# A change to a kernel

A Trainium2 kernel in Tile for eight cores. Each change is traced through the code before it is run; then its result is given, and at the end why.

## The inputs

From the reference program:

~~~python
D_MODEL = 1024
BATCH = 1
SEQ = 1024
DEPTH = 1
GRID_W = 64
CTX_LEN = 256
N_DIR = 2
N_BRANCH = 2
EPS = 1e-6
LRU_WIDTH = 1024
LRU_HEADS = 16
LRU_HEAD_DIM = LRU_WIDTH // LRU_HEADS
LRU_CONV = 4
LRU_C = 8.0
SSD_INNER = 2 * D_MODEL
SSD_HEAD_DIM = 64
SSD_HEADS = SSD_INNER // SSD_HEAD_DIM
SSD_GROUPS = 4
SSD_STATE = 128
SSD_CONV = 4
SSD_CHUNK = 128
SSD_CONV_DIM = SSD_INNER + 2 * SSD_GROUPS * SSD_STATE
FFN_DIM = 2816
FFN_CONV = 3
IN_SIZES = (LRU_WIDTH, LRU_WIDTH, SSD_INNER, SSD_CONV_DIM, N_DIR * SSD_HEADS, N_BRANCH * D_MODEL)
IN_DIM = 2 * LRU_WIDTH + SSD_INNER + SSD_CONV_DIM + N_DIR * SSD_HEADS + N_BRANCH * D_MODEL
kernel_name = "hybrid_rglru_ssd_convffn_dit"
~~~

## The kernel

This version passes the check below. Parts that the changes do not touch are left out, as marked.

~~~python
import concourse.bass as bass
from concourse import mybir
F32 = mybir.dt.float32
BF = mybir.dt.bfloat16
AF = mybir.ActivationFunctionType
OP = mybir.AluOpType
EPS = 1e-6
ALL = ("core_a", "core_b", "hbm")
GROUPS = [list(range(8))]
def input_shard_spec():
    return {
        "ada_w": (None, None, ALL),
        "ada_b": (None, ALL),
        "lru_conv_w": (None, None, ALL),
        "lru_conv_b": (None, ALL),
        "lru_wa": (None, None, ALL, None, None),
        "lru_ba": (None, None, ALL),
        "lru_wx": (None, None, ALL, None, None),
        "lru_bx": (None, None, ALL),
        "lru_lambda": (None, None, ALL),
        "ssd_dt_bias": (None, None, ALL),
        "ssd_a_log": (None, None, ALL),
# ... lines 23 to 26 left out
def kernel(tc, ins, outs):
    nc = tc.nc
    V, S, G, T, D = nc.vector, nc.scalar, nc.gpsimd, nc.tensor, nc.sync
    out = outs[0]
    pid = D.partition_id()
    const = tc.alloc_tile_pool(name="const", bufs=1)
    psp = tc.alloc_tile_pool(name="ps", bufs=8, space=bass.MemoryType.PSUM)
    def bank(shape, dt=F32, nm="bank"):
        return psp.tile(shape, dt, name=nm, tag="bank")
    def ct(shape, dt, nm, pool=None):
        return (pool or const).tile(shape, dt, name=nm, tag=nm)
    def memset(eng, ap, v):
        eng.memset(ap, v)
    w_ssdproj = const.tile([128, 16, 1024], BF, name="w_ssdproj", tag="w32")
    xown = ct([128, 1024], BF, "xown")
    fw_row = ct([128, 1024], BF, "fw_row")
    hpool = tc.alloc_tile_pool(name="hpool", bufs=1, side="right")
    hT = ct([128, 8, 1280], BF, "hT", hpool)
    NW = 1288
    W = ct([128, 8, NW], BF, "W", hpool)
    front = tc.alloc_tile_pool(name="front", bufs=1)
# ... lines 48 to 50 left out
    D.dma_start(out=pa[0:8, :], in_=ins["c"][0, :].rearrange("(k p) -> k p", p=128))
    S.dma_start(out=pa[8:16, :], in_=ins["c_ctx"][:].rearrange("(k p) -> k p", p=128))
    D.dma_start(out=pa[16:22, :], in_=ins["ada_b"][0, :].rearrange("(k p) -> k p", p=128))
    S.dma_start(out=pa[22:30, :], in_=ins["norm_mix_w"][0, :].rearrange("(k p) -> k p", p=128))
    for kk in range(0, 8, 4):
        D.dma_start(out=ada[:, kk:kk + 4, :], in_=ins["ada_w"][0, kk * 128:(kk + 4) * 128, :].rearrange("(k p) c -> p k c", p=128))
    xst = []
    for i in range(5):
        xt = front.tile([128, 2, 1024], BF, name="xst", tag="xst", bufs=5)
        src = ins["ctx"][0] if i == 0 else ins["x"][0, (i - 1) * 256:i * 256, :]
        S.dma_start(out=xt[:], in_=src.rearrange("(i p) c -> p i c", p=128))
        xst += [xt[:, 0, :], xt[:, 1, :]]
    ZX, ZB = 4096, 6144
    g4 = pid // 2
    CXS, CB, CC, CLX, CZ, CLG, CGT, CDT = 0, 256, 384, 512, 640, 896, 1024, 1280
    w_in = ins["w_in"]
    def ldw(c0, off, n):
        D.dma_start(out=W[:, :, c0:c0 + n], in_=w_in[0, :, bass.ds(off, n)].rearrange("(k p) c -> p k c", p=128))
    ldw(CDT, pid * 4 + 7168, 4)
# ... lines 70 to 76 left out
    NPB = 96
    pb = ct([NPB, 128], BF, "pb")
    V.memset(pb[:], 0.0)
    rows = []
    def ldrow(src, n):
        r = len(rows)
        rows.extend([0] * n)
        D.dma_start(out=pb[r:r + n, 0:src.shape[-1]], in_=src)
        return r
    scw = ins["ssd_conv_w"]
    scb = ins["ssd_conv_b"]
    R_LCW = ldrow(ins["lru_conv_w"][0], 4)
    R_XCW = ldrow(scw[0, :, bass.ds(pid * 256, 128)], 4)
# ... lines 90 to 92 left out
    R_LCB = ldrow(ins["lru_conv_b"][0:1, :], 1)
    R_BCB = ldrow(scb[0:1, bass.ds(g4 * 128 + 2048, 128)], 1)
    R_CCB = ldrow(scb[0:1, bass.ds(g4 * 128 + 2560, 128)], 1)
    R_BA = ldrow(ins["lru_ba"][0], 2)
    R_BX = ldrow(ins["lru_bx"][0], 2)
    R_LAM = ldrow(ins["lru_lambda"][0], 2)
    R_SNW = ldrow(ins["ssd_norm_w"][0, :].rearrange("(k p) -> k p", p=128), 16)
    R_NFW = ldrow(ins["norm_ffn_w"][0, :].rearrange("(k p) -> k p", p=128), 8)
    fcw = ins["ffn_conv_w"][0].rearrange("a b c -> (a b) c")
    R_FCW = ldrow(fcw[:, 0:128], 9)
    ldrow(fcw[:, 128:256], 9)
    ldrow(fcw[:, 256:352], 9)
    R_FCB = ldrow(ins["ffn_conv_b"][0:1, 0:128], 1)
# ... lines 106 to 110 left out
    D.dma_start(out=dtb[:], in_=ins["ssd_dt_bias"][0].rearrange("a b -> (a b)").partition_broadcast(128))
    D.dma_start(out=alog[:], in_=ins["ssd_a_log"][0].rearrange("a b -> (a b)").partition_broadcast(128))
    dsk = ct([128, 4], BF, "dsk")
    D.dma_start(out=dsk[:], in_=ins["ssd_d"][0].partition_broadcast(128))
    brow = ct([128, 384], BF, "brow")
    V.memset(brow[:], 0.0)
    D.dma_start(out=brow[0:1, 0:256], in_=scb[0:1, bass.ds(pid * 256, 256)])
    D.dma_start(out=brow[0:1, 256:384], in_=scb[0:1, bass.ds(g4 * 128 + 2048, 128)])
    wg = ct([128, 2, 2, 128], BF, "wg")
    V.memset(wg[:], 0.0)
    for gi, nm in enumerate(("lru_wa", "lru_wx")):
# ... lines 122 to 125 left out
    D.dma_start(out=w_ssdproj[:], in_=ins["ssd_proj"][0].rearrange("(k p) c -> p k c", p=128))
    D.dma_start(out=xown[:], in_=ins["x"][0, bass.ds(pid * 128, 128), :])
    D.dma_start(out=fw_row[:], in_=ins["final_norm_w"][:].partition_broadcast(128))
    ident = ct([128, 128], BF, "ident")
    V.memset(ident[:], 0.0)
    G.affine_select(out=ident[:], in_=ident[:], compare_op=OP.not_equal, fill=1.0, base=0, pattern=[[-1, 128]], channel_multiplier=1)
# ... lines 132 to 134 left out
    G.affine_select(out=U32[:], in_=ones32[:], compare_op=OP.is_ge, fill=0.0, base=0, pattern=[[1, 128]], channel_multiplier=-1)
    L32 = ct([128, 128], F32, "L32")
    G.affine_select(out=L32[:], in_=ones32[:], compare_op=OP.is_ge, fill=0.0, base=0, pattern=[[-1, 128]], channel_multiplier=1)
    NEG = -1e30
    mask = ct([128, 2, 4, 128], BF, "mask")
    V.memset(mask[:], 0.0)
    G.affine_select(out=mask[:, 0], in_=mask[:, 0], compare_op=OP.is_ge, fill=NEG, base=0, pattern=[[0, 4], [1, 128]], channel_multiplier=-1)
    G.affine_select(out=mask[:, 1], in_=mask[:, 1], compare_op=OP.is_ge, fill=NEG, base=0, pattern=[[0, 4], [-1, 128]], channel_multiplier=1)
    sel = ct([128, 8, 128], BF, "sel")
    V.memset(sel[:], 0.0)
    for sp in range(3):
        G.affine_select(out=sel[:], in_=sel[:], compare_op=OP.not_equal, fill=1.0, base=-8 * sp, pattern=[[-1, 8], [0, 128]], channel_multiplier=1)
# ... lines 147 to 149 left out
    onesc = ct([128, 1], BF, "onesc")
    V.memset(onesc[:], 1.0)
    nhalf = ct([128, 16], F32, "nhalf")
    V.memset(nhalf[:], -0.5)
    def rsqrt_mean(dst, ssq, n, tmp):
        G.tensor_scalar(tmp, ssq, 1.0 / n, EPS, OP.mult, OP.add)
        G.tensor_tensor(dst, tmp, nhalf[:, 0:ssq.shape[1]], OP.pow)
    ET = mybir.EngineType
# ... lines 158 to 174 left out
    def sumsq(i):
        junk = front.tile([128, 1024], BF, name="junkA", bufs=1)
        S.activation(junk[:], xst[i], AF.Square, accum_out=ssq[:, i:i + 1])
    xns, tps = {}, {}
    def xscale(i):
        rsqrt_mean(rstd[:, i:i + 2], ssq[:, i:i + 2], 1024.0, rtmp[:, i:i + 2])
        for j in (i, i + 1):
            xns[j] = front.tile([128, 1024], BF, name="xn", bufs=3)
            V.tensor_scalar(xns[j][:], xst[j], rstd[:, j:j + 1], None, OP.mult)
    def xtrans(j):
        tps[j] = bank([128, 8, 128], BF)
        for k in range(8):
            T.transpose(tps[j][:, k, :], xns[j][:, k * 128:(k + 1) * 128], ident[:])
    def xevac(j):
        V.tensor_copy(hT[:, :, j * 128:(j + 1) * 128], tps[j][:])
    AB = ct([128, 4, 8], F32, "AB")
    def modx(half):
        sl = slice(256 + half * 512, 768 + half * 512)
        for k in range(8):
            V.tensor_scalar(hT[:, k, sl], hT[:, k, sl], AB[:, 0, k:k + 1], AB[:, 2, k:k + 1], OP.mult, OP.add)
# ... lines 195 to 201 left out
    with tc.collective(replica_groups=GROUPS, shared_outs=[mods[:]], sems=1) as cc:
        inc = cc.remote_dma_broadcast_einops(mods[:], mods_mine[:], remote_sem=cc.sems[0], repeat="R p f -> S p R f")
# ... lines 204 to 206 left out
        for i in range(2, 6, 2):
# ... lines 208 to 213 left out
            sumsq(i + 3)
        cc.wait_inc(cc.sems[0], inc, acquire=[mods[:]])
    xscale(6)
    xevac(4)
# ... lines 218 to 238 left out
    grow = ct([128, 2, 1024], BF, "grow")
    AB2 = ct([128, 2, 8], F32, "AB2")
    gtA = ct([128, 8, 256], BF, "gtA")
    ylA = ct([128, 8, 128], BF, "ylA")
    gA = ct([128, 8, 2, 128], BF, "gA")
    def a2a(dst, src, pattern):
        with tc.collective(replica_groups=GROUPS, shared_outs=[dst], sems=1) as cc:
            inc = cc.remote_dma_broadcast_einops(dst, src, remote_sem=cc.sems[0], rearrange=pattern)
            cc.wait_inc(cc.sems[0], inc, acquire=[dst])
    front.release()
    mix = tc.alloc_tile_pool(name="mix", bufs=1, reuse_waits="tile")
    wk = tc.alloc_tile_pool(name="wk", bufs=2, reuse_waits="tile")
    pe_order = tc.manual_schedule(engines={ET.PE})
# ... lines 252 to 257 left out
    def gt_tile(i):
        ps = bank([128, 264])
        for k in range(8):
            T.matmul(ps[:], hT[:, k, i * 128:(i + 1) * 128], W[:, k, CGT:CGT + 264], start=(k == 0), stop=(k == 7))
        gf = wk.tile([128, 256], F32, name="gf", tag="e0")
        S.activation(gf[:], ps[:, 0:256], AF.Tanh, scale=0.5)
        V.tensor_scalar(gt[:, i - 2, :], gf[:], 0.5, 0.5, OP.mult, OP.add)
        V.tensor_tensor(v4(xr)[:, :, i, :], ps[:, 256:264].rearrange("p (d h) -> p d h", d=2), dtb2, OP.add)
# ... lines 266 to 273 left out
    SEG = [(0, 256, 2), (256, 512, 262), (768, 512, 774)]
    xp = ct([128, 5, 1288], BF, "xp", mix)
    for c0 in (0, 258):
        G.memset(xp[:, :, c0:c0 + (2 if c0 == 0 else 4)], 0.0)
    G.memset(xp[:, :, 1286:1288], 0.0)
    ev = [0]
    def evac(dst, src):
        ev[0] += 1
        if ev[0] % 2:
            S.copy(dst, src)
        else:
            V.tensor_copy(dst, src)
    def proj1(col, si, seg, fn):
        t0, n, dst = seg
        ps = bank([128, 512])
        for k in range(8):
            T.matmul(ps[:, 0:n], W[:, k, col:col + 128], hT[:, k, t0:t0 + n], start=(k == 0), stop=(k == 7))
        fn(si, ps, n, dst)
    def proj(m, col):
        for si, seg in enumerate(SEG if m != 3 else SEG[1:]):
            proj1(col, si, seg, lambda si, ps, n, dst: evac(xp[:, m, dst:dst + n], ps[:, 0:n]))
# ... lines 295 to 308 left out
    pbT = ct([128, NPB], F32, "pbT")
    V.tensor_copy(pbT[:], pb_ps[:])
    NDG = 20
# ... lines 312 to 328 left out
    for t0, n, dst in SEG:
        ps = bank([128, 512])
# ... lines 331 to 335 left out
    hh = ct([128, 2, 1280], BF, "hh", mix)
    for d in range(2):
        tr = mix.tile([128, 1280], F32, name="tr")
        ti = mix.tile([128, 1280], BF, name="ti")
        for t0, n, dst in SEG:
# ... lines 341 to 346 left out
        av = mix.tile([128, 1280], F32, name="av")
        th = mix.tile([128, 1280], F32, name="th")
# ... lines 349 to 353 left out
        bq = mix.tile([128, 1280], BF, name="bq")
        S.activation(bq[:], th[:], AF.Sqrt)
        V.scalar_tensor_tensor(ti[:], ti[:], 1.0, u[:], OP.add, OP.mult)
        iu = bq
        V.tensor_tensor(iu[:], ti[:], bq[:], OP.mult)
        if d == 0:
            V.tensor_tensor_scan(hh[:, 0, :], av[:], iu[:], 0.0, OP.mult, OP.add)
        else:
            V.tensor_tensor_scan(hh[:, 1, 0:256][:, ::-1], av[:, 0:256][:, ::-1], iu[:, 0:256][:, ::-1], 0.0, OP.mult, OP.add)
            V.tensor_tensor_scan(hh[:, 1, 256:1280][:, ::-1], av[:, 256:1280][:, ::-1], iu[:, 256:1280][:, ::-1], hh[:, 1, 0:1], OP.mult, OP.add)
        if d == 0:
            proj1(CXS, 0, SEG[2], lambda si, ps, n, dst: evac(xp[:, 0, dst:dst + n], ps[:, 0:n]))
            cs_ps = bank([128, 160])
            T.matmul(cs_ps[:, 0:40], U32[:], da[:, 0:40], start=True, stop=True)
            T.matmul(cs_ps[:, 40:80], L32[:], da[:, 40:80], start=True, stop=True)
            T.matmul(cs_ps[:, 80:160], ones32[:], da[:], start=True, stop=True)
            cs, tot, wst, etot, lmc = sm("cs"), sm("tot"), sm("wst"), sm("etot"), sm("lmc")
            V.tensor_copy(cs[:], cs_ps[:, 0:80])
            S.activation(etot[:], cs_ps[:, 80:160], AF.Exp)
            V.tensor_tensor(tot[:], cs_ps[:, 80:160], cs[:], OP.subtract)
            S.activation(wst[:], tot[:], AF.Exp)
            V.tensor_tensor(wst[:], wst[:], dtt[:], OP.mult)
            V.tensor_tensor(lmc[:], ldt[:], cs[:], OP.subtract)
            spl = ct([128, 8, 24], BF, "spl", mix)
            rv = cs[:].rearrange("p (d i h) -> p d i h", d=2, i=10)[:, :, 2:10, :]
            for sp in range(3):
                sv = spl[:, :, sp * 8:(sp + 1) * 8].rearrange("p c (d h) -> p d c h", d=2)
                for dd in range(2):
                    V.tensor_copy(sv[:, dd], rv[:, dd])
                    if sp < 2:
                        V.tensor_tensor(rv[:, dd], rv[:, dd], sv[:, dd], OP.subtract)
            csT = ct([128, 1024], BF, "csT", mix)
            G.memset(csT[:], 0.0)
    proj(1, CXS + 128)
    tq = bank([24, 1024], BF)
    for c in range(8):
        T.transpose(tq[:, c * 128:(c + 1) * 128], spl[:, c, :], ident[:])
    V.tensor_copy(csT[0:24, :], tq[:])
    xB = ct([128, 10, 384], BF, "xB", mix)
    for i in range(10):
        base = 2 + i * 128 if i < 2 else 262 + (i - 2) * 128
        ps = bank([128, 384])
        T.matmul(ps[:], onesr[:], brow[:], start=True, stop=False, skip_group_check=True)
        for m in range(3):
            for j in range(4):
                T.matmul(ps[:, m * 128:(m + 1) * 128], xp[:, m, base + j - 2:base + j + 126], diag[:, 4 + m * 4 + j, :], start=False, stop=(j == 3), skip_group_check=True)
        S.activation(xB[:, i, :], ps[:], AF.Silu)
    proj(3, CC)
    v4e = v4(etot)
    v4w = v4(wst)
    prev = [mix.tile([128, 8, 256], BF, name="prev%d" % d, tag=("tr", "th")[d]) for d in range(2)]
    xsv = xB[:, :, 0:256].rearrange("p i (h q) -> p i h q", h=4)
    orders = [list(range(10)), [1, 0] + list(range(9, 1, -1))]
    st = [None, None]
    def state_step(n):
        for d in range(2):
            i = orders[d][n]
            if i >= 2:
                S.copy(prev[d][:, i - 2, :], st[d][:])
            if n == 9:
                continue
            xw = wk.tile([128, 4, 64], BF, name="xw%d" % d, bufs=3)
            (V if d == 0 else G).tensor_tensor(xw[:], xsv[:, i], v4w[:, d, i, :].unsqueeze(2).to_broadcast([128, 4, 64]), OP.mult)
            ps = bank([128, 256])
            T.matmul(ps[:], xB[:, i, 256:384], xw[:].rearrange("p h q -> p (h q)"), start=True, stop=True)
            new = wk.tile([128, 256], F32, name="st%d" % d)
            if st[d] is None:
                V.tensor_copy(new[:], ps[:])
            else:
                V.tensor_tensor(new[:].rearrange("p (h q) -> p h q", h=4), st[d][:].rearrange("p (h q) -> p h q", h=4), v4e[:, d, i, :].unsqueeze(2).to_broadcast([128, 4, 64]), OP.mult)
                V.tensor_tensor(new[:], new[:], ps[:], OP.add)
            st[d] = new
    BT = ct([128, 2, 1024], BF, "BT", mix)
    zs = ct([128, 2, 1024], BF, "zs", mix)
    glg = ct([128, 1024], BF, "glg", mix)
    cbs = ct([128, 8, 128], BF, "cbs", mix)
    def btq(q, half):
        ps = bank([128, 512])
        base = 262 + half * 512
        for j in range(4):
            T.matmul(ps[:], diag[:, 4 + (2 + q) * 4 + j, :], xp[:, 2 + q, base + j - 2:base + j + 510], start=(j == 0), stop=(j == 3))
        rb = (R_BCB, R_CCB)[q]
        S.activation(BT[:, q, half * 512:(half + 1) * 512], ps[:], AF.Silu, bias=pbT[:, rb:rb + 1])
    def cbh(half):
        ps = bank([128, 4, 128])
        for c in range(4):
            cc_ = half * 4 + c
            T.matmul(ps[:, c, :], BT[:, 0, cc_ * 128:(cc_ + 1) * 128], BT[:, 1, cc_ * 128:(cc_ + 1) * 128], start=True, stop=True)
        V.tensor_copy(cbs[:, half * 4:(half + 1) * 4, :], ps[:])
    def zproj(t, half):
        proj1(CZ + t * 128, half, SEG[1 + half], lambda si, ps, n, dst: S.activation(zs[:, t, si * 512:(si + 1) * 512], ps[:], AF.Silu))
    def lgproj(half):
        proj1(CLG, half, SEG[1 + half], lambda si, ps, n, dst: V.tensor_copy(glg[:, si * 512:(si + 1) * 512], ps[:]))
    dI = ct([128, 4, 128], BF, "dI", mix)
    V.tensor_tensor(dI[:], ident[:].unsqueeze(1).to_broadcast([128, 4, 128]), dsk[:].unsqueeze(2).to_broadcast([128, 4, 128]), OP.mult)
    gg = ct([128, 2, 1024], BF, "gg", mix)
    blocks = [(half, pr) for half in range(2) for pr in range(2)]
    MC = {}
    def ssd_args(b):
        half, pr = blocks[b]
        hsl = slice(half * 512, (half + 1) * 512)
        for hq in range(2):
            h = pr * 2 + hq
            es = []
            for d in range(2):
                dh = d * 4 + h
                ps = bank([128, 512])
                T.matmul(ps[:], sel[:, dh, :], csT[:, hsl], start=True, stop=True)
                cst = wk.tile([128, 4, 128], BF, name="cst%d%d" % (hq, d))
                cf = cst[:].rearrange("p c l -> p (c l)")
                S.activation(cf, ps[:], AF.Exp)
                V.tensor_tensor(cf, BT[:, 1, hsl], cf, OP.mult)
                MC[b, "c", hq, d] = cst
                ps2 = bank([128, 512])
                T.matmul(ps2[:], ident[:], mask[:, d].rearrange("p c l -> p (c l)"), start=True, stop=False)
                T.matmul(ps2[:], sel[:, dh, :], csT[:, hsl], start=False, stop=True)
                e = wk.tile([128, 512], BF, name="e%d" % d)
                for c in range(4):
                    col = d * 40 + (2 + half * 4 + c) * 4 + h
                    S.activation(e[:, c * 128:(c + 1) * 128], ps2[:, c * 128:(c + 1) * 128], AF.Exp, bias=lmc[:, col:col + 1])
                es.append(e)
            mt = wk.tile([128, 4, 128], BF, name="mt%d" % hq)
            mf = mt[:].rearrange("p c l -> p (c l)")
            V.tensor_tensor(mf, es[0][:], es[1][:], OP.add)
            V.tensor_tensor(mf, mf, cbs[:, half * 4:(half + 1) * 4, :].rearrange("p c l -> p (c l)"), OP.mult)
            V.tensor_tensor(mt[:], mt[:], dI[:, h, :].unsqueeze(1).to_broadcast([128, 4, 128]), OP.add)
            MC[b, "m", hq] = mt
    def ssd_y(b):
        half, pr = blocks[b]
        yp = bank([128, 4, 128])
        for c in range(4):
            cc_ = half * 4 + c
            for hq in range(2):
                o = yp[hq * 64:(hq + 1) * 64, c, :]
                hc = (pr * 2 + hq) * 64
                T.matmul(o, xB[:, 2 + cc_, hc:hc + 64], MC[b, "m", hq][:, c, :], start=True, stop=False, skip_group_check=True)
                for d in range(2):
                    T.matmul(o, prev[d][:, cc_, hc:hc + 64], MC[b, "c", hq, d][:, c, :], start=False, stop=(d == 1), skip_group_check=True)
        V.tensor_tensor(gg[:, pr, half * 512:(half + 1) * 512], yp[:].rearrange("p c l -> p (c l)"), zs[:, pr, half * 512:(half + 1) * 512], OP.mult)
    fill = [lambda: btq(0, 0), lambda: btq(1, 0), lambda: btq(0, 1), lambda: btq(1, 1), lambda: cbh(0), lambda: (cbh(1), zproj(0, 0)), lambda: zproj(0, 1), lambda: zproj(1, 0), lambda: zproj(1, 1), lambda: lgproj(0)]
    for n in range(10):
        state_step(n)
        fill[n]()
    ssd_args(0)
    lgproj(1)
    hpool.release()
    r1 = tc.alloc_tile_pool(name="r1", bufs=1, side="right", reuse_waits="tile")
    w_lruproj = r1.tile([128, 8, 1024], BF, name="w_lruproj", tag="w16")
    w_out = ct([128, 8, 1024], BF, "w_outt", r1)
    D.dma_start(out=w_lruproj[:], in_=ins["lru_proj"][0].rearrange("(k p) c -> p k c", p=128))
    D.dma_start(out=w_out[:], in_=ins["w_out"][0].rearrange("(k p) c -> p k c", p=128))
    ssd_args(1)
    ssd_y(0)
    ssd_args(2)
    ssd_y(1)
    ssd_args(3)
    ssd_y(2)
    ssd_y(3)
    S.activation(glg[:], glg[:], AF.Gelu_apprx_tanh)
    yl = ct([128, 1024], BF, "yl", mix)
    ysum = hh[:, 0, 256:1280]
    V.tensor_tensor(ysum, hh[:, 0, 256:1280], hh[:, 1, 256:1280], OP.add)
    V.tensor_tensor(yl[:], ysum, glg[:], OP.mult)
    fdiag = ct([128, 27, 128], BF, "fdiag", r1)
    for k in range(16):
        V.tensor_scalar(w_ssdproj[:, k, :], w_ssdproj[:, k, :], pbT[:, R_SNW + k:R_SNW + k + 1], None, OP.mult)
    for i in range(27):
        V.tensor_scalar(fdiag[:, i, :], ident[:], pbT[:, R_FCW + i:R_FCW + i + 1], None, OP.mult)
    for q, base in ((0, 16), (1, 40)):
        gb_ = mix.tile([128, 8, 128], BF, name="gbc", tag="ti")
        V.tensor_copy(gb_[:], m48[:, base:base + 8, 0].unsqueeze(2).to_broadcast([128, 8, 128]))
        for half in range(2):
            ps = bank([128, 512])
            for k in range(4):
                T.matmul(ps[:, k * 128:(k + 1) * 128], gb_[:, half * 4 + k, :], ident[:], start=True, stop=True)
            V.tensor_copy(grow[:, q, half * 512:(half + 1) * 512], ps[:])
    pe_order.__exit__(None, None, None)
    a2a(ylA[:], yl[:].rearrange("p (s f) -> p s f", s=8), "R p S f -> S p R f")
    a2a(gA[:], gg[:].rearrange("p t (s f) -> p t s f", s=8), "R p t S f -> S p R t f")
    wk.release()
    mix.release()
    late = tc.alloc_tile_pool(name="late", bufs=1)
    wl = tc.alloc_tile_pool(name="wl", bufs=2)
    w_up = ct([128, 8, 704], BF, "w_up", late)
    D.dma_start(out=w_up[:, :, 0:352], in_=ins["ffn_w_up"][0, :, bass.ds(pid * 352, 352)].rearrange("(k p) c -> p k c", p=128))
    D.dma_start(out=w_up[:, :, 352:704], in_=ins["ffn_w_up"][0, :, bass.ds(pid * 352 + 2816, 352)].rearrange("(k p) c -> p k c", p=128))
    upad = ct([128, 3, 18, 66], BF, "upad", late)
    G.memset(upad[:], 0.0)
    gsq = ct([128, 8, 2, 128], BF, "gsq", late)
    S.activation(gsq[:], gA[:], AF.Square)
    sq_ps = bank([128, 4])
    for r in range(8):
        for t in range(2):
            T.matmul(sq_ps[:, r // 2:r // 2 + 1], gsq[:, r, t, :], onesc[:], start=(r % 2 == 0 and t == 0), stop=(r % 2 == 1 and t == 1))
    gss = ct([128, 4], F32, "gss", late)
    gtm = ct([128, 4], F32, "gtm", late)
    grs = ct([128, 4], F32, "grs", late)
    V.tensor_copy(gss[:], sq_ps[:])
    rsqrt_mean(grs[:], gss[:], 512.0, gtm[:])
    mm = ct([128, 1024], F32, "mm", late)
    acc = ct([128, 1024], F32, "acc", late)
    for half in range(2):
        hs = slice(half * 512, (half + 1) * 512)
        ps = bank([128, 512])
        for r in range(8):
            T.matmul(ps[:], ylA[:, r, :], w_lruproj[:, r, hs], start=(r == 0), stop=(r == 7))
        V.tensor_tensor(mm[:, hs].rearrange("p (r f) -> p r f", r=4), ps[:].rearrange("p (r f) -> p r f", r=4), gtA[:, half * 4:(half + 1) * 4, 0:128], OP.mult)
    for g in range(4):
        for half in range(2):
            hs = slice(half * 512, (half + 1) * 512)
            ps = bank([128, 512])
            for n in range(4):
                r, t = g * 2 + n // 2, n % 2
                T.matmul(ps[:], gA[:, r, t, :], w_ssdproj[:, r * 2 + t, hs], start=(n == 0), stop=(n == 3))
            if g == 0:
                V.tensor_scalar(acc[:, hs], ps[:], grs[:, 0:1], None, OP.mult)
            else:
                V.scalar_tensor_tensor(acc[:, hs], ps[:], grs[:, g:g + 1], acc[:, hs], OP.mult, OP.add)
    w_dnA = const.tile([128, 8, 2, 1024], BF, name="w_dnA", tag="w32")
    w_dnB = r1.tile([128, 8, 1024], BF, name="w_dnB", tag="w16")
    wd = ins["ffn_w_down"][0].rearrange("(r q) c -> r q c", q=352)
    for t in range(2):
        D.dma_start(out=w_dnA[:, :, t, :], in_=wd[:, t * 128:t * 128 + 128, :].rearrange("r p c -> p r c"))
    D.dma_start(out=w_dnB[0:96, :, :], in_=wd[:, 256:352, :].rearrange("r p c -> p r c"))
    mb = ct([128, 1024], BF, "mb", late)
    V.tensor_tensor(acc[:].rearrange("p (r f) -> p r f", r=8), acc[:].rearrange("p (r f) -> p r f", r=8), gtA[:, :, 128:256], OP.mult)
    V.tensor_tensor(mb[:], acc[:], mm[:], OP.add)
    def tok2ch(src, fn):
        tp = bank([128, 8, 128], BF)
        for k in range(8):
            T.transpose(tp[:, k, :], src[:, k * 128:(k + 1) * 128], ident[:])
        fn(tp)
    mT = ct([128, 8, 128], BF, "mT", late)
    tok2ch(mb, lambda tp: V.tensor_copy(mT[:], tp[:]))
    x1 = ct([128, 1024], F32, "x1", late)
    for half in range(2):
        hs = slice(half * 512, (half + 1) * 512)
        ps = bank([128, 512])
        for k in range(8):
            T.matmul(ps[:], mT[:, k, :], w_out[:, k, hs], start=(k == 0), stop=(k == 7))
        V.tensor_tensor(x1[:, hs], ps[:], grow[:, 0, hs], OP.mult)
        V.tensor_tensor(x1[:, hs], x1[:, hs], xown[:, hs], OP.add)
    def norm_tok(src, dst, nm, post=None):
        jk = wl.tile([128, 1024], BF, name="jk")
        s1 = ct([128, 1], F32, nm + "s", late)
        s2 = ct([128, 1], F32, nm + "t", late)
        s3 = ct([128, 1], F32, nm + "r", late)
        S.activation(jk[:], src[:], AF.Square, accum_out=s1[:])
        rsqrt_mean(s3[:], s1[:], 1024.0, s2[:])
        if post is None:
            V.tensor_scalar(dst[:], src[:], s3[:], None, OP.mult)
        else:
            V.scalar_tensor_tensor(dst[:], src[:], s3[:], post[:], OP.mult, OP.mult)
    x1n = ct([128, 1024], BF, "x1n", late)
    norm_tok(x1, x1n, "n1")
    h2 = ct([128, 8, 128], BF, "h2", late)
    def mod2(tp):
        for k in range(8):
            V.tensor_scalar(h2[:, k, :], tp[:, k, :], AB2[:, 0, k:k + 1], AB2[:, 1, k:k + 1], OP.mult, OP.add)
    tok2ch(x1n, mod2)
    h2A = ct([128, 8, 8, 128], BF, "h2A", late)
    with tc.collective(replica_groups=GROUPS, shared_outs=[h2A[:]], sems=1) as cc:
        inc = cc.remote_dma_broadcast_einops(h2A[:], h2[:], remote_sem=cc.sems[0], repeat="R p k f -> S p R k f")
        cc.wait_inc(cc.sems[0], inc, acquire=[h2A[:]])
    MS = (128, 128, 96)
    vv = ct([128, 3, 1024], BF, "vv", late)
    glu = ct([128, 3, 1024], BF, "glu", late)
    G.memset(glu[96:128, 2, :], 0.0)
    for m in range(3):
        M = MS[m]
        for half in range(2):
            for uv in range(2):
                ps = bank([128, 512])
                c0 = uv * 352 + m * 128
                for k in range(8):
                    T.matmul(ps[0:M, :], w_up[:, k, c0:c0 + M], h2A[:, half * 4:(half + 1) * 4, k, :], start=(k == 0), stop=(k == 7))
                if uv == 0:
                    S.copy(upad[0:M, m, 1 + half * 8:9 + half * 8, 1:65], ps[0:M, :].rearrange("p (a b) -> p a b", b=64))
                else:
                    V.tensor_copy(vv[0:M, m, half * 512:(half + 1) * 512], ps[0:M, :])
        for half in range(2):
            ps = bank([128, 512])
            for j in range(9):
                dy, dx = j // 3, j % 3
                T.matmul(ps[0:M, :].rearrange("p (a b) -> p a b", b=64), fdiag[0:M, m * 9 + j, 0:M], upad[0:M, m, half * 8 + dy:half * 8 + dy + 8, dx:dx + 64], start=(j == 0), stop=(j == 8))
            ug = wl.tile([128, 512], BF, name="ug")
            S.activation(ug[0:M, :], ps[0:M, :], AF.Gelu_apprx_tanh, bias=pbT[0:M, R_FCB + m:R_FCB + m + 1])
            V.tensor_tensor(glu[0:M, m, half * 512:(half + 1) * 512], ug[0:M, :], vv[0:M, m, half * 512:(half + 1) * 512], OP.mult)
    gluA = ct([128, 8, 3, 128], BF, "gluA", late)
    a2a(gluA[:], glu[:].rearrange("p t (s f) -> p t s f", s=8), "R p t S f -> S p R t f")
    x2 = acc
    for half in range(2):
        hs = slice(half * 512, (half + 1) * 512)
        ps = bank([128, 512])
        for n in range(24):
            r, t = n // 3, n % 3
            M = MS[t]
            T.matmul(ps[:], gluA[0:M, r, t, :], (w_dnA[:, r, t, hs] if t < 2 else w_dnB[0:96, r, hs]), start=(n == 0), stop=(n == 23))
        V.tensor_tensor(x2[:, hs], ps[:], grow[:, 1, hs], OP.mult)
        V.tensor_tensor(x2[:, hs], x2[:, hs], x1[:, hs], OP.add)
    yo = ct([128, 1024], BF, "yo", late)
    norm_tok(x2, yo, "n2", fw_row)
    yA = late.tile([128, 8, 1024], BF, name="yA", tag="h2A")
    with tc.collective(replica_groups=GROUPS, shared_outs=[yA[:]], sems=1) as cc:
        inc = cc.remote_dma_broadcast_einops(yA[:], yo[:], remote_sem=cc.sems[0], repeat="R p f -> S p R f")
        cc.wait_inc(cc.sems[0], inc, acquire=[yA[:]])
    ov = out[0].rearrange("(r p) c -> p r c", p=128)
    D.dma_start(out=ov[:, 0:4, :], in_=yA[:, 0:4, :])
    S.dma_start(out=ov[:, 4:8, :], in_=yA[:, 4:8, :])
    wl.release()
    late.release()
    r1.release()
    psp.release()
    const.release()
~~~

## The check

Each version is built for the chip and then run in the instruction-level simulator with its race detector on. The run must end, and the outputs must be finite and agree with the reference within bounds. A version can fail by a data race, a semaphore race, a deadlock, NaN or inf, wrong values, a read of memory that it has not written, or a refusal by the build. The simulator fills memory that was never written with NaN and refuses most reads of bytes that still belong to an earlier tile. Tile gives a tile its slot at its first write; tiles of one tag take their slots in the order in which the code first writes them, while other ready work may be reordered; a deadlock over slots is found when the kernel is built.

## Change 1, to the kernel above

~~~diff
--- before.py
+++ after.py
@@ -374,21 +374,23 @@
             S.activation(wst[:], tot[:], AF.Exp)
             V.tensor_tensor(wst[:], wst[:], dtt[:], OP.mult)
             V.tensor_tensor(lmc[:], ldt[:], cs[:], OP.subtract)
-            spl = ct([128, 8, 24], BF, "spl", mix)
-            rv = cs[:].rearrange("p (d i h) -> p d i h", d=2, i=10)[:, :, 2:10, :]
-            for sp in range(3):
-                sv = spl[:, :, sp * 8:(sp + 1) * 8].rearrange("p c (d h) -> p d c h", d=2)
-                for dd in range(2):
-                    V.tensor_copy(sv[:, dd], rv[:, dd])
-                    if sp < 2:
-                        V.tensor_tensor(rv[:, dd], rv[:, dd], sv[:, dd], OP.subtract)
-            csT = ct([128, 1024], BF, "csT", mix)
+            spl = ct([128, 2, 8, 24], BF, "spl", mix)
+            for q, src in enumerate((cs, lmc)):
+                rv = src[:].rearrange("p (d i h) -> p d i h", d=2, i=10)[:, :, 2:10, :]
+                for sp in range(3):
+                    sv = spl[:, q, :, sp * 8:(sp + 1) * 8].rearrange("p c (d h) -> p d c h", d=2)
+                    for dd in range(2):
+                        V.tensor_copy(sv[:, dd], rv[:, dd])
+                        if sp < 2:
+                            V.tensor_tensor(rv[:, dd], rv[:, dd], sv[:, dd], OP.subtract)
+            csT = ct([128, 2, 1024], BF, "csT", mix)
             G.memset(csT[:], 0.0)
     proj(1, CXS + 128)
-    tq = bank([24, 1024], BF)
-    for c in range(8):
-        T.transpose(tq[:, c * 128:(c + 1) * 128], spl[:, c, :], ident[:])
-    V.tensor_copy(csT[0:24, :], tq[:])
+    for q in range(2):
+        tq = bank([24, 1024], BF)
+        for c in range(8):
+            T.transpose(tq[:, c * 128:(c + 1) * 128], spl[:, q, c, :], ident[:])
+        V.tensor_copy(csT[0:24, q, :], tq[:])
     xB = ct([128, 10, 384], BF, "xB", mix)
     for i in range(10):
         base = 2 + i * 128 if i < 2 else 262 + (i - 2) * 128
@@ -443,7 +445,7 @@
     def zproj(t, half):
         proj1(CZ + t * 128, half, SEG[1 + half], lambda si, ps, n, dst: S.activation(zs[:, t, si * 512:(si + 1) * 512], ps[:], AF.Silu))
     def lgproj(half):
-        proj1(CLG, half, SEG[1 + half], lambda si, ps, n, dst: V.tensor_copy(glg[:, si * 512:(si + 1) * 512], ps[:]))
+        proj1(CLG, half, SEG[1 + half], lambda si, ps, n, dst: S.activation(glg[:, si * 512:(si + 1) * 512], ps[:], AF.Gelu_apprx_tanh))
     dI = ct([128, 4, 128], BF, "dI", mix)
     V.tensor_tensor(dI[:], ident[:].unsqueeze(1).to_broadcast([128, 4, 128]), dsk[:].unsqueeze(2).to_broadcast([128, 4, 128]), OP.mult)
     gg = ct([128, 2, 1024], BF, "gg", mix)
@@ -458,7 +460,7 @@
             for d in range(2):
                 dh = d * 4 + h
                 ps = bank([128, 512])
-                T.matmul(ps[:], sel[:, dh, :], csT[:, hsl], start=True, stop=True)
+                T.matmul(ps[:], sel[:, dh, :], csT[:, 0, hsl], start=True, stop=True)
                 cst = wk.tile([128, 4, 128], BF, name="cst%d%d" % (hq, d))
                 cf = cst[:].rearrange("p c l -> p (c l)")
                 S.activation(cf, ps[:], AF.Exp)
@@ -466,11 +468,12 @@
                 MC[b, "c", hq, d] = cst
                 ps2 = bank([128, 512])
                 T.matmul(ps2[:], ident[:], mask[:, d].rearrange("p c l -> p (c l)"), start=True, stop=False)
-                T.matmul(ps2[:], sel[:, dh, :], csT[:, hsl], start=False, stop=True)
+                for c in range(4):
+                    cc_ = half * 4 + c
+                    T.matmul(ps2[:, c * 128:(c + 1) * 128], csT[:, 1, cc_ * 128:(cc_ + 1) * 128], sel[:, dh, :], start=False, stop=False, skip_group_check=True)
+                T.matmul(ps2[:], sel[:, dh, :], csT[:, 0, hsl], start=False, stop=True)
                 e = wk.tile([128, 512], BF, name="e%d" % d)
-                for c in range(4):
-                    col = d * 40 + (2 + half * 4 + c) * 4 + h
-                    S.activation(e[:, c * 128:(c + 1) * 128], ps2[:, c * 128:(c + 1) * 128], AF.Exp, bias=lmc[:, col:col + 1])
+                S.activation(e[:], ps2[:], AF.Exp)
                 es.append(e)
             mt = wk.tile([128, 4, 128], BF, name="mt%d" % hq)
             mf = mt[:].rearrange("p c l -> p (c l)")
@@ -490,12 +493,17 @@
                 for d in range(2):
                     T.matmul(o, prev[d][:, cc_, hc:hc + 64], MC[b, "c", hq, d][:, c, :], start=False, stop=(d == 1), skip_group_check=True)
         V.tensor_tensor(gg[:, pr, half * 512:(half + 1) * 512], yp[:].rearrange("p c l -> p (c l)"), zs[:, pr, half * 512:(half + 1) * 512], OP.mult)
-    fill = [lambda: btq(0, 0), lambda: btq(1, 0), lambda: btq(0, 1), lambda: btq(1, 1), lambda: cbh(0), lambda: (cbh(1), zproj(0, 0)), lambda: zproj(0, 1), lambda: zproj(1, 0), lambda: zproj(1, 1), lambda: lgproj(0)]
+    fill = [lambda: btq(0, 0), lambda: btq(1, 0), lambda: btq(0, 1), lambda: btq(1, 1), lambda: cbh(0), lambda: (cbh(1), lgproj(0)), lambda: lgproj(1), lambda: zproj(0, 0), lambda: zproj(1, 0), lambda: zproj(0, 1)]
     for n in range(10):
         state_step(n)
         fill[n]()
+    yl = ct([128, 1024], BF, "yl", mix)
+    ysum = hh[:, 0, 256:1280]
+    V.tensor_tensor(ysum, hh[:, 0, 256:1280], hh[:, 1, 256:1280], OP.add)
+    V.tensor_tensor(yl[:], ysum, glg[:], OP.mult)
+    a2a(ylA[:], yl[:].rearrange("p (s f) -> p s f", s=8), "R p S f -> S p R f")
     ssd_args(0)
-    lgproj(1)
+    zproj(1, 1)
     hpool.release()
     r1 = tc.alloc_tile_pool(name="r1", bufs=1, side="right", reuse_waits="tile")
     w_lruproj = r1.tile([128, 8, 1024], BF, name="w_lruproj", tag="w16")
@@ -507,18 +515,8 @@
     ssd_args(2)
     ssd_y(1)
     ssd_args(3)
-    ssd_y(2)
-    ssd_y(3)
-    S.activation(glg[:], glg[:], AF.Gelu_apprx_tanh)
-    yl = ct([128, 1024], BF, "yl", mix)
-    ysum = hh[:, 0, 256:1280]
-    V.tensor_tensor(ysum, hh[:, 0, 256:1280], hh[:, 1, 256:1280], OP.add)
-    V.tensor_tensor(yl[:], ysum, glg[:], OP.mult)
-    fdiag = ct([128, 27, 128], BF, "fdiag", r1)
     for k in range(16):
         V.tensor_scalar(w_ssdproj[:, k, :], w_ssdproj[:, k, :], pbT[:, R_SNW + k:R_SNW + k + 1], None, OP.mult)
-    for i in range(27):
-        V.tensor_scalar(fdiag[:, i, :], ident[:], pbT[:, R_FCW + i:R_FCW + i + 1], None, OP.mult)
     for q, base in ((0, 16), (1, 40)):
         gb_ = mix.tile([128, 8, 128], BF, name="gbc", tag="ti")
         V.tensor_copy(gb_[:], m48[:, base:base + 8, 0].unsqueeze(2).to_broadcast([128, 8, 128]))
@@ -527,40 +525,46 @@
             for k in range(4):
                 T.matmul(ps[:, k * 128:(k + 1) * 128], gb_[:, half * 4 + k, :], ident[:], start=True, stop=True)
             V.tensor_copy(grow[:, q, half * 512:(half + 1) * 512], ps[:])
-    pe_order.__exit__(None, None, None)
-    a2a(ylA[:], yl[:].rearrange("p (s f) -> p s f", s=8), "R p S f -> S p R f")
+    ssd_y(2)
+    ssd_y(3)
     a2a(gA[:], gg[:].rearrange("p t (s f) -> p t s f", s=8), "R p t S f -> S p R t f")
     wk.release()
     mix.release()
     late = tc.alloc_tile_pool(name="late", bufs=1)
-    wl = tc.alloc_tile_pool(name="wl", bufs=2)
     w_up = ct([128, 8, 704], BF, "w_up", late)
     D.dma_start(out=w_up[:, :, 0:352], in_=ins["ffn_w_up"][0, :, bass.ds(pid * 352, 352)].rearrange("(k p) c -> p k c", p=128))
     D.dma_start(out=w_up[:, :, 352:704], in_=ins["ffn_w_up"][0, :, bass.ds(pid * 352 + 2816, 352)].rearrange("(k p) c -> p k c", p=128))
     upad = ct([128, 3, 18, 66], BF, "upad", late)
     G.memset(upad[:], 0.0)
+    hsl = lambda half: slice(half * 512, (half + 1) * 512)
+    mm = ct([128, 1024], F32, "mm", late)
+    acc = ct([128, 1024], F32, "acc", late)
+    mb = ct([128, 1024], BF, "mb", late)
+    mT = ct([128, 8, 128], BF, "mT", late)
+    for half in range(2):
+        ps = bank([128, 512])
+        for r in range(8):
+            T.matmul(ps[:], ylA[:, r, :], w_lruproj[:, r, hsl(half)], start=(r == 0), stop=(r == 7))
+        V.tensor_tensor(mm[:, hsl(half)].rearrange("p (r f) -> p r f", r=4), ps[:].rearrange("p (r f) -> p r f", r=4), gtA[:, half * 4:(half + 1) * 4, 0:128], OP.mult)
+    for k in range(8):
+        V.tensor_tensor(w_out[:, k, :], w_out[:, k, :], grow[:, 0, :], OP.mult)
+    fdiag = ct([128, 18, 128], BF, "fdiag", r1)
+    for i in range(18):
+        V.tensor_scalar(fdiag[:, i, :], ident[:], pbT[:, R_FCW + i:R_FCW + i + 1], None, OP.mult)
     gsq = ct([128, 8, 2, 128], BF, "gsq", late)
-    S.activation(gsq[:], gA[:], AF.Square)
     sq_ps = bank([128, 4])
-    for r in range(8):
-        for t in range(2):
-            T.matmul(sq_ps[:, r // 2:r // 2 + 1], gsq[:, r, t, :], onesc[:], start=(r % 2 == 0 and t == 0), stop=(r % 2 == 1 and t == 1))
+    for g in range(4):
+        S.activation(gsq[:, 2 * g:2 * g + 2], gA[:, 2 * g:2 * g + 2], AF.Square)
+        for n in range(4):
+            T.matmul(sq_ps[:, g:g + 1], gsq[:, 2 * g + n // 2, n % 2, :], onesc[:], start=(n == 0), stop=(n == 3))
     gss = ct([128, 4], F32, "gss", late)
     gtm = ct([128, 4], F32, "gtm", late)
     grs = ct([128, 4], F32, "grs", late)
     V.tensor_copy(gss[:], sq_ps[:])
     rsqrt_mean(grs[:], gss[:], 512.0, gtm[:])
-    mm = ct([128, 1024], F32, "mm", late)
-    acc = ct([128, 1024], F32, "acc", late)
     for half in range(2):
-        hs = slice(half * 512, (half + 1) * 512)
-        ps = bank([128, 512])
-        for r in range(8):
-            T.matmul(ps[:], ylA[:, r, :], w_lruproj[:, r, hs], start=(r == 0), stop=(r == 7))
-        V.tensor_tensor(mm[:, hs].rearrange("p (r f) -> p r f", r=4), ps[:].rearrange("p (r f) -> p r f", r=4), gtA[:, half * 4:(half + 1) * 4, 0:128], OP.mult)
-    for g in range(4):
-        for half in range(2):
-            hs = slice(half * 512, (half + 1) * 512)
+        hs = hsl(half)
+        for g in range(4):
             ps = bank([128, 512])
             for n in range(4):
                 r, t = g * 2 + n // 2, n % 2
@@ -569,98 +573,143 @@
                 V.tensor_scalar(acc[:, hs], ps[:], grs[:, 0:1], None, OP.mult)
             else:
                 V.scalar_tensor_tensor(acc[:, hs], ps[:], grs[:, g:g + 1], acc[:, hs], OP.mult, OP.add)
+        V.tensor_tensor(acc[:, hs].rearrange("p (r f) -> p r f", r=4), acc[:, hs].rearrange("p (r f) -> p r f", r=4), gtA[:, half * 4:(half + 1) * 4, 128:256], OP.mult)
+        V.tensor_tensor(mb[:, hs], acc[:, hs], mm[:, hs], OP.add)
     w_dnA = const.tile([128, 8, 2, 1024], BF, name="w_dnA", tag="w32")
     w_dnB = r1.tile([128, 8, 1024], BF, name="w_dnB", tag="w16")
     wd = ins["ffn_w_down"][0].rearrange("(r q) c -> r q c", q=352)
+    D.dma_start(out=w_dnB[0:96, :, :], in_=wd[:, 256:352, :].rearrange("r p c -> p r c"))
     for t in range(2):
         D.dma_start(out=w_dnA[:, :, t, :], in_=wd[:, t * 128:t * 128 + 128, :].rearrange("r p c -> p r c"))
-    D.dma_start(out=w_dnB[0:96, :, :], in_=wd[:, 256:352, :].rearrange("r p c -> p r c"))
-    mb = ct([128, 1024], BF, "mb", late)
-    V.tensor_tensor(acc[:].rearrange("p (r f) -> p r f", r=8), acc[:].rearrange("p (r f) -> p r f", r=8), gtA[:, :, 128:256], OP.mult)
-    V.tensor_tensor(mb[:], acc[:], mm[:], OP.add)
-    def tok2ch(src, fn):
-        tp = bank([128, 8, 128], BF)
-        for k in range(8):
-            T.transpose(tp[:, k, :], src[:, k * 128:(k + 1) * 128], ident[:])
-        fn(tp)
-    mT = ct([128, 8, 128], BF, "mT", late)
-    tok2ch(mb, lambda tp: V.tensor_copy(mT[:], tp[:]))
-    x1 = ct([128, 1024], F32, "x1", late)
+    xps = [bank([128, 512]) for half in range(2)]
     for half in range(2):
-        hs = slice(half * 512, (half + 1) * 512)
-        ps = bank([128, 512])
-        for k in range(8):
-            T.matmul(ps[:], mT[:, k, :], w_out[:, k, hs], start=(k == 0), stop=(k == 7))
-        V.tensor_tensor(x1[:, hs], ps[:], grow[:, 0, hs], OP.mult)
-        V.tensor_tensor(x1[:, hs], x1[:, hs], xown[:, hs], OP.add)
-    def norm_tok(src, dst, nm, post=None):
-        jk = wl.tile([128, 1024], BF, name="jk")
-        s1 = ct([128, 1], F32, nm + "s", late)
+        T.matmul(xps[half][:], ident[:], xown[:, hsl(half)], start=True, stop=False)
+    for q in range(2):
+        tp = bank([128, 4, 128], BF)
+        for k in range(4):
+            kk = q * 4 + k
+            T.transpose(tp[:, k, :], mb[:, kk * 128:(kk + 1) * 128], ident[:])
+        V.tensor_copy(mT[:, q * 4:(q + 1) * 4, :], tp[:])
+        for k in range(q * 4, q * 4 + 4):
+            for half in range(2):
+                T.matmul(xps[half][:], mT[:, k, :], w_out[:, k, hsl(half)], start=False, stop=(k == 7))
+    jk = ct([128, 2, 512], BF, "jk", late)
+    def rstd_of(pss, nm):
+        s1 = ct([128, 2], F32, nm + "s", late)
         s2 = ct([128, 1], F32, nm + "t", late)
         s3 = ct([128, 1], F32, nm + "r", late)
-        S.activation(jk[:], src[:], AF.Square, accum_out=s1[:])
-        rsqrt_mean(s3[:], s1[:], 1024.0, s2[:])
-        if post is None:
-            V.tensor_scalar(dst[:], src[:], s3[:], None, OP.mult)
-        else:
-            V.scalar_tensor_tensor(dst[:], src[:], s3[:], post[:], OP.mult, OP.mult)
+        S.activation(jk[:, 0, :], pss[0][:], AF.Square, scale=1.0 / 32.0, accum_out=s1[:, 0:1])
+        S.activation(jk[:, 1, :], pss[1][:], AF.Square, scale=1.0 / 32.0, accum_out=s1[:, 1:2])
+        G.scalar_tensor_tensor(s2[:], s1[:, 0:1], EPS, s1[:, 1:2], OP.add, OP.add)
+        G.tensor_tensor(s3[:], s2[:], nhalf[:, 0:1], OP.pow)
+        return s3
+    n1 = rstd_of(xps, "n1")
     x1n = ct([128, 1024], BF, "x1n", late)
-    norm_tok(x1, x1n, "n1")
-    h2 = ct([128, 8, 128], BF, "h2", late)
-    def mod2(tp):
-        for k in range(8):
-            V.tensor_scalar(h2[:, k, :], tp[:, k, :], AB2[:, 0, k:k + 1], AB2[:, 1, k:k + 1], OP.mult, OP.add)
-    tok2ch(x1n, mod2)
-    h2A = ct([128, 8, 8, 128], BF, "h2A", late)
-    with tc.collective(replica_groups=GROUPS, shared_outs=[h2A[:]], sems=1) as cc:
-        inc = cc.remote_dma_broadcast_einops(h2A[:], h2[:], remote_sem=cc.sems[0], repeat="R p k f -> S p R k f")
-        cc.wait_inc(cc.sems[0], inc, acquire=[h2A[:]])
+    h2 = [ct([128, 4, 128], BF, "h2%d" % q, late) for q in range(2)]
+    h2A = [ct([128, 8, 4, 128], BF, "h2A%d" % q, late) for q in range(2)]
+    with tc.collective(replica_groups=GROUPS, shared_outs=[h2A[0][:], h2A[1][:]], sems=2) as cc:
+        incs = []
+        for q in range(2):
+            V.tensor_scalar(x1n[:, hsl(q)], xps[q][:], n1[:], None, OP.mult)
+            tp = bank([128, 4, 128], BF)
+            for k in range(4):
+                kk = q * 4 + k
+                T.transpose(tp[:, k, :], x1n[:, kk * 128:(kk + 1) * 128], ident[:])
+            for k in range(4):
+                kk = q * 4 + k
+                if k % 2:
+                    S.activation(h2[q][:, k, :], tp[:, k, :], AF.Identity, scale=AB2[:, 0, kk:kk + 1], bias=AB2[:, 1, kk:kk + 1])
+                else:
+                    V.tensor_scalar(h2[q][:, k, :], tp[:, k, :], AB2[:, 0, kk:kk + 1], AB2[:, 1, kk:kk + 1], OP.mult, OP.add)
+            incs.append(cc.remote_dma_broadcast_einops(h2A[q][:], h2[q][:], remote_sem=cc.sems[q], repeat="R p k f -> S p R k f"))
+        for q in range(2):
+            cc.wait_inc(cc.sems[q], incs[q], acquire=[h2A[q][:]])
+    x1h = ct([128, 1024], BF, "x1h", late)
+    x1l = ct([128, 1024], BF, "x1l", late)
+    for half in range(2):
+        S.copy(x1h[:, hsl(half)], xps[half][:])
+        V.tensor_tensor(x1l[:, hsl(half)], xps[half][:], x1h[:, hsl(half)], OP.subtract)
     MS = (128, 128, 96)
     vv = ct([128, 3, 1024], BF, "vv", late)
-    glu = ct([128, 3, 1024], BF, "glu", late)
-    G.memset(glu[96:128, 2, :], 0.0)
-    for m in range(3):
+    glu = [ct([128, 1024], BF, "glu%d" % m, late) for m in range(3)]
+    gluA = [ct([128, 8, 128], BF, "gluA%d" % m, late) for m in range(3)]
+    ug = ct([128, 2, 512], BF, "ug", late)
+    cacc = ct([96, 16, 64], F32, "cacc", late)
+    G.memset(glu[2][96:128, :], 0.0)
+    def up_mm(ps, m, uv, half, ks):
         M = MS[m]
-        for half in range(2):
-            for uv in range(2):
-                ps = bank([128, 512])
-                c0 = uv * 352 + m * 128
-                for k in range(8):
-                    T.matmul(ps[0:M, :], w_up[:, k, c0:c0 + M], h2A[:, half * 4:(half + 1) * 4, k, :], start=(k == 0), stop=(k == 7))
-                if uv == 0:
-                    S.copy(upad[0:M, m, 1 + half * 8:9 + half * 8, 1:65], ps[0:M, :].rearrange("p (a b) -> p a b", b=64))
-                else:
-                    V.tensor_copy(vv[0:M, m, half * 512:(half + 1) * 512], ps[0:M, :])
+        c0 = uv * 352 + m * 128
+        for k in ks:
+            T.matmul(ps[0:M, :], w_up[:, k, c0:c0 + M], h2A[k // 4][:, half * 4:(half + 1) * 4, k % 4, :], start=(k == 0), stop=(k == 7))
+    def up_evac(ps, m, uv, half):
+        M = MS[m]
+        if uv == 0:
+            S.copy(upad[0:M, m, 1 + half * 8:9 + half * 8, 1:65], ps[0:M, :].rearrange("p (a b) -> p a b", b=64))
+        else:
+            V.tensor_copy(vv[0:M, m, hsl(half)], ps[0:M, :])
+    def gate(m, half, src):
+        M = MS[m]
+        S.activation(ug[0:M, half, :], src, AF.Gelu_apprx_tanh, bias=pbT[0:M, R_FCB + m:R_FCB + m + 1])
+        V.tensor_tensor(glu[m][0:M, hsl(half)], ug[0:M, half, :], vv[0:M, m, hsl(half)], OP.mult)
+    def send(m):
+        a2a(gluA[m][:], glu[m][:].rearrange("p (s f) -> p s f", s=8), "R p S f -> S p R f")
+    order = [(uv, half) for uv in range(2) for half in range(2)]
+    pss = {o: bank([128, 512]) for o in order}
+    for ks in (range(0, 4), range(4, 8)):
+        for uv, half in order:
+            up_mm(pss[uv, half], 2, uv, half, ks)
+            if 7 in ks:
+                up_evac(pss[uv, half], 2, uv, half)
+    for j in range(9):
+        src = upad[0:96, 2, j // 3:j // 3 + 16, j % 3:j % 3 + 64]
+        w = pbT[0:96, R_FCW + 18 + j:R_FCW + 19 + j]
+        if j == 0:
+            V.tensor_scalar(cacc[:], src, w, None, OP.mult)
+        else:
+            V.scalar_tensor_tensor(cacc[:], src, w, cacc[:], OP.mult, OP.add)
+    for half in range(2):
+        gate(2, half, cacc[:, half * 8:(half + 1) * 8, :].rearrange("p a b -> p (a b)"))
+    send(2)
+    for m in range(2):
+        for uv, half in order:
+            ps = bank([128, 512])
+            up_mm(ps, m, uv, half, range(8))
+            up_evac(ps, m, uv, half)
         for half in range(2):
             ps = bank([128, 512])
             for j in range(9):
                 dy, dx = j // 3, j % 3
-                T.matmul(ps[0:M, :].rearrange("p (a b) -> p a b", b=64), fdiag[0:M, m * 9 + j, 0:M], upad[0:M, m, half * 8 + dy:half * 8 + dy + 8, dx:dx + 64], start=(j == 0), stop=(j == 8))
-            ug = wl.tile([128, 512], BF, name="ug")
-            S.activation(ug[0:M, :], ps[0:M, :], AF.Gelu_apprx_tanh, bias=pbT[0:M, R_FCB + m:R_FCB + m + 1])
-            V.tensor_tensor(glu[0:M, m, half * 512:(half + 1) * 512], ug[0:M, :], vv[0:M, m, half * 512:(half + 1) * 512], OP.mult)
-    gluA = ct([128, 8, 3, 128], BF, "gluA", late)
-    a2a(gluA[:], glu[:].rearrange("p t (s f) -> p t s f", s=8), "R p t S f -> S p R t f")
-    x2 = acc
+                T.matmul(ps[:].rearrange("p (a b) -> p a b", b=64), fdiag[:, m * 9 + j, :], upad[:, m, half * 8 + dy:half * 8 + dy + 8, dx:dx + 64], start=(j == 0), stop=(j == 8))
+            gate(m, half, ps[:])
+        send(m)
+    for r in range(8):
+        V.tensor_tensor(w_dnB[0:96, r, :], w_dnB[0:96, r, :], grow[0:96, 1, :], OP.mult)
+    for t in range(2):
+        for r in range(8):
+            V.tensor_tensor(w_dnA[:, r, t, :], w_dnA[:, r, t, :], grow[:, 1, :], OP.mult)
+    yps = [bank([128, 512]) for half in range(2)]
     for half in range(2):
-        hs = slice(half * 512, (half + 1) * 512)
-        ps = bank([128, 512])
-        for n in range(24):
-            r, t = n // 3, n % 3
-            M = MS[t]
-            T.matmul(ps[:], gluA[0:M, r, t, :], (w_dnA[:, r, t, hs] if t < 2 else w_dnB[0:96, r, hs]), start=(n == 0), stop=(n == 23))
-        V.tensor_tensor(x2[:, hs], ps[:], grow[:, 1, hs], OP.mult)
-        V.tensor_tensor(x2[:, hs], x2[:, hs], x1[:, hs], OP.add)
-    yo = ct([128, 1024], BF, "yo", late)
-    norm_tok(x2, yo, "n2", fw_row)
-    yA = late.tile([128, 8, 1024], BF, name="yA", tag="h2A")
-    with tc.collective(replica_groups=GROUPS, shared_outs=[yA[:]], sems=1) as cc:
-        inc = cc.remote_dma_broadcast_einops(yA[:], yo[:], remote_sem=cc.sems[0], repeat="R p f -> S p R f")
-        cc.wait_inc(cc.sems[0], inc, acquire=[yA[:]])
+        T.matmul(yps[half][:], ident[:], x1h[:, hsl(half)], start=True, stop=False)
+        T.matmul(yps[half][:], ident[:], x1l[:, hsl(half)], start=False, stop=False)
+    for t in (2, 0, 1):
+        M = MS[t]
+        for r in range(8):
+            for half in range(2):
+                hs = hsl(half)
+                T.matmul(yps[half][:], gluA[t][0:M, r, :], (w_dnA[:, r, t, hs] if t < 2 else w_dnB[0:96, r, hs]), start=False, stop=(t == 1 and r == 7))
+    n2 = rstd_of(yps, "n2")
+    yo = [ct([128, 512], BF, "yo%d" % q, late) for q in range(2)]
+    yA = [late.tile([128, 8, 512], BF, name="yA%d" % q, tag="h2A%d" % q) for q in range(2)]
     ov = out[0].rearrange("(r p) c -> p r c", p=128)
-    D.dma_start(out=ov[:, 0:4, :], in_=yA[:, 0:4, :])
-    S.dma_start(out=ov[:, 4:8, :], in_=yA[:, 4:8, :])
-    wl.release()
+    with tc.collective(replica_groups=GROUPS, shared_outs=[yA[0][:], yA[1][:]], sems=2) as cc:
+        incs = []
+        for q in range(2):
+            V.scalar_tensor_tensor(yo[q][:], yps[q][:], n2[:], fw_row[:, hsl(q)], OP.mult, OP.mult)
+            incs.append(cc.remote_dma_broadcast_einops(yA[q][:], yo[q][:], remote_sem=cc.sems[q], repeat="R p f -> S p R f"))
+        for q in range(2):
+            cc.wait_inc(cc.sems[q], incs[q], acquire=[yA[q][:]])
+            (D, S)[q].dma_start(out=ov[:, :, hsl(q)], in_=yA[q][:])
+    pe_order.__exit__(None, None, None)
     late.release()
     r1.release()
     psp.release()
~~~

### Trace

**Step 1. The hunks in order.**
- SSD prep: `spl` becomes [128, 2, 8, 24] and `csT` [128, 2, 1024]; `lmc` is split beside `cs`; two `tq` banks.
- `lgproj` evacuates through Gelu on ScalarE.
- `ssd_args`: four matmuls add `lmc` into `ps2`; one Exp without bias.
- `fill` is reordered; `yl` and the `ylA` exchange move up; `zproj(1, 1)` replaces `lgproj(1)` before `hpool.release()`.
- `fdiag` shrinks to 18 and moves; `grow` comes before `ssd_y(2)`; `pe_order` ends at the kernel's end.
- `late`: `wl` goes; `xps` carry the residual; `w_out`, `w_dnA` and `w_dnB` are scaled by `grow`; statistics are read from PSUM.
- `h2A`, `glu`, `gluA`, `yo` and `yA` are split; the third FFN block convolves on VectorE in `cacc`; residual through `x1h`/`x1l`.

**Step 2. Does splitting in place corrupt `lmc`?** `V.tensor_tensor(lmc[:], ldt[:], cs[:], OP.subtract)` precedes the loop, so `lmc` takes the unsplit `cs`. At q=0 `cs` becomes residuals; at q=1 `lmc` does. `tot` was taken earlier, and the bias that read `lmc` is removed. For q=1, sp=2 the slice is columns 16:24, shape [128, 2, 8, 4] after the rearrange, matching `rv`. No printed later reader wants the old `lmc`.

**Step 3. Is the matmul form of `lmc` right?** Each transpose puts [128, 24] at `tq[0:24, c*128:...]`; 1024 bf16 elements are 2048 bytes, one bank. Row `sp*8 + d*4 + h` is what `sel[:, dh, :]` selects. With `csT[:, 1, cc_*128:...]` stationary and `sel` moving, out[p, l] is the sum of the three parts of `lmc` at position p, the same for all l. That equals the old bias column `d*40 + (2+half*4+c)*4 + h`. Rows 24 to 127 are zero from `G.memset(csT[:], 0.0)`, both q included.

**Step 4. Does `ps2` accumulate?** The mask matmul has `start=True` over all 512 columns, so every bit is set. The four 128-column matmuls have `start=False` and add; the closing 512-column one adds too. The Trainium skill's PSUM page states that such a matmul adds wherever the bit is set. The interior ones carry `skip_group_check=True`. Masked entries stay near -1e30 and Exp gives 0.

**Step 5. Are all projections made before `hT` and `W` go?** The fills call `lgproj(0)` at n=5, `lgproj(1)` at 6, then `zproj(0,0)`, `(1,0)`, `(0,1)`; `zproj(1,1)` follows `ssd_args(0)`, before `hpool.release()`. `yl` reads both halves of `glg` after both Gelus. `ssd_y(0)` comes later and needs `zs[:, 0, 0:512]`, written at n=7. All four `zs` quarters exist before `ssd_y(3)`.

**Step 6. Do the `wk` slots still turn?** Tags `cst*` and `mt*` have two slots. `ssd_args(2)` takes those of block 0 after `ssd_y(0)`; `ssd_args(3)` those of block 1 after `ssd_y(1)`. Blocks 2 and 3 stay live across the `gb_` matmuls, which use tag `ti` and one bank each. No cycle.

**Step 7. Space.** `spl` grows by 384 bytes and `csT` by 2048, 2432 together in `mix`. Many `const` and `mix` tiles lie in left-out lines, so the peak cannot be formed. In `late`, dropping `wl` (6144) and `x1` (4096) pays for `x1h`+`x1l` (4096), `cacc` (4096), `ug` (2048) and `jk` (2048): growth of 2048. `fdiag` gives back 9 × 256 = 2304 in `r1`. The `mix` growth remains an open risk.

**Step 8. Could eight banks deadlock?** `xps` are first written by the `xown` matmuls, before any `tp`. Holding two, the first half uses one `tp` at a time. The four `pss` banks make six live even while `x1l` still reads `xps`. They are first written in order (0,0), (0,1), (1,0), (1,1). `yps` are first written after `send(1)`'s inputs were computed. PE in program order always waits on something produced earlier in the code.

**Step 9. Do the residual sums hold?** `xps[half]` starts with `ident` times `xown`, then takes k=0..7; stop is at k=7. Scaling `w_out[:, k, :]` by `grow[:, 0, :]` multiplies each output column, as the old multiply did. `yps` start with `x1h`, add `x1l`, then t in (2, 0, 1); stop is at t=1, r=7. Both down weights are scaled by `grow[:, 1]` before use, B on partitions 0 to 95, the only ones loaded and read.

**Step 10. Statistics.** Square with scale 1/32 sums x²/1024 over 512 columns into `s1[:, 0:1]` and `s1[:, 1:2]`. `G.scalar_tensor_tensor` adds EPS and both; `pow` with -0.5 follows. All operands of GpSimd are in SBUF, which meets the skill's rule that GpSimd cannot touch PSUM. Whether Pool takes this opcode is not stated by the Trainium skill.

**Step 11. Do ScalarE and VectorE collide on `tp`?** Odd k goes through `S.activation`, even k through VectorE, in one bank. Tile's bank tracking serializes two engines on a bank of one tensor. The written slices of `h2[q]` are disjoint. `scale` and `bias` are [128, 1] float32 operands, which the skill's ScalarE page allows as pointers.

**Step 12. Exchanges.** Each q has its own `cc.sems[q]` and its own `wait_inc`, so increments cannot mix. `yA0` and `h2A0` are both 8192 bytes and share a tag; `yA` is declared in `shared_outs`, and the readers of `h2A` are the `up_mm` matmuls, all before. The output DMA for q stands after `wait_inc` with `acquire=[yA[q][:]]`. The two DMAs cover columns 0:512 and 512:1024.

**Step 13. FFN.** For m=2, `c0` is 256 or 608 and M=96, ending at 352 or 704. At j=8 `upad[0:96, 2, 2:18, 2:66]` ends exactly at the 18 × 66 border, written by `G.memset` and `S.copy`. The weight column `R_FCW + 18 + j` is the row that the third `ldrow` of `fcw` filled. For m=1, j=8 `fdiag` index is 17, the last of 18. `glu[2][96:128]` is zeroed before `send(2)` sends all partitions.

**Step 14. The gated norm.** For g=3 `gsq[:, 6:8]` feeds column 3. Each group ends before the next `start` in the bank, so cleared bits lose no data. `acc` and `mb` are completed per half with `gtA` rows 0:4, then 4:8.

**Step 15. Forecast.** No fault is established. The riskiest new access is the partial-column accumulation in `ps2`, closed by the full-width mask matmul with `start=True`. What remains is the `mix` growth against unseen sizes, and builder acceptance of the Pool instruction. A pass is the likelier outcome.

Verdict before the run: it passes the check (chance of passing: 73 in 100).

### Result

The version was refused by the build.

~~~text
ValueError: I-1955: Engine Pool is invalid for TensorScalarPtr instruction. Must be DVE. A scalar_tensor_tensor runs only on the Vector engine (DVE), and the compiler refuses the program. Use nc.vector.scalar_tensor_tensor
~~~

## Trying a fix

Steps 10 and 15 named this risk. The message rejects `TensorScalarPtr` on Pool, which is `G.scalar_tensor_tensor` in `rstd_of`, reached through `n1` and `n2`, and demands DVE. The repair issues it from `nc.vector`. No other printed line has that call on `G`.

~~~diff
--- before.py
+++ after.py
@@ -601,5 +601,5 @@
         S.activation(jk[:, 0, :], pss[0][:], AF.Square, scale=1.0 / 32.0, accum_out=s1[:, 0:1])
         S.activation(jk[:, 1, :], pss[1][:], AF.Square, scale=1.0 / 32.0, accum_out=s1[:, 1:2])
-        G.scalar_tensor_tensor(s2[:], s1[:, 0:1], EPS, s1[:, 1:2], OP.add, OP.add)
+        V.scalar_tensor_tensor(s2[:], s1[:, 0:1], EPS, s1[:, 1:2], OP.add, OP.add)
         G.tensor_tensor(s3[:], s2[:], nhalf[:, 0:1], OP.pow)
         return s3
~~~

The sum is now issued from VectorE with an immediate, a form the kernel already uses for `ti`. Operands stay the same [128, 1] float32 columns in SBUF, and Tile orders the sum before the `pow` on Pool, whose form `rsqrt_mean` already uses. No bytes are added. The refusal may have hidden a later fault: the 2432 bytes added in `mix`, or bank order now that `pe_order` spans the whole kernel. A pass is the likelier outcome. Chance of passing: 77 in 100.

The patched version passed the check.

The run confirms that `V.scalar_tensor_tensor` in `rstd_of` cures the fault for the check and that the rest of change 1 passes with it; the patched version was not run on a chip. The patch gives up only the placing of this sum on Pool. One reading in the forecast is false: `pe_order` does not span "the whole kernel", since `pe_order = tc.manual_schedule(engines={ET.PE})` stands after `front.release()`.

## Why change 1 failed

The deciding rule comes from the message: a `scalar_tensor_tensor` runs only on the Vector engine. It looks at the opcode and the engine, so operands in SBUF do not help.

Before the change the mean was formed in `rsqrt_mean`, by `G.tensor_scalar` with two immediates and `G.tensor_tensor` with `OP.pow`, and both passed on Pool. The change had two accumulator columns to sum with EPS and chose a third opcode.

On a chip. The build refuses this version, so no program exists and nothing reaches a chip.

The trace in hindsight. Step 10 stopped at the right line and checked that the operands of `G.scalar_tensor_tensor` lie in SBUF, but it left open whether Pool takes the opcode. Legal memory does not settle that. Step 15 named builder acceptance as a leftover risk, yet ranked the `ps2` accumulation above it, and its forecast of a pass was wrong.

The printed passing kernel gave a hint: its Pool compute calls in view are `memset`, `affine_select`, `tensor_scalar` and `tensor_tensor`, while every printed `scalar_tensor_tensor` is on `V`. The line was the first use of that opcode on Pool in view.

Step 8 overstates one order: PE order puts the `yps` matmuls after the convolution matmuls, not after the VectorE products that `send(1)` sends. Step 15 also misplaces the mask matmul: it has `start=True` and opens the accumulation in `ps2`, while the 512-column `sel` matmul with `start=False, stop=True` closes it, as step 4 has it. The worry of step 7 about growth in `mix` did not come true: the patched version keeps the same `spl` and `csT` and passes.

To carry over. When a change puts an operation on the Pool engine, check that Pool accepts that opcode as well as that its operands are in SBUF. A `scalar_tensor_tensor` must be issued on the Vector engine.
